# A change to a kernel

A Trainium2 kernel in raw Bass. Each change is traced through the code before it is run; then its result is given, and at the end why.

## The inputs

From the reference program:

~~~python
D_MODEL = 1024
BATCH = 1
SEQ = 1024
DEPTH = 1
DEC_BATCH = 8
DEC_SEQ = 4
PAST_LEN = 1024
PAGE_SIZE = 128
HEAD_DIM = 64
A_HEADS = 8
A_KV_HEADS = 2
A_GROUP = A_HEADS // A_KV_HEADS
IDX_HEADS = 8
IDX_DIM = 64
TOPK_MAX = 256
B_HEADS = 4
N_GROUPS = 3
DILATED_GROUPS = ((128, 1), (512, 4), (2048, 16))
MEM_TOKENS = 256
MEM_HEADS = 4
D_FF = ((8 * D_MODEL // 3 + 255) // 256) * 256
ROPE_THETA = 10000.0
RMS_EPS = 1e-6
BLOCK_Q = 128
A_Q = A_HEADS * HEAD_DIM
A_KV = A_KV_HEADS * HEAD_DIM
IDX_Q = IDX_HEADS * IDX_DIM
B_W = B_HEADS * HEAD_DIM
MEM_W = MEM_HEADS * HEAD_DIM
IN_SPLITS = (A_Q, A_KV, A_KV, IDX_Q, IDX_DIM, IDX_HEADS) + (B_W,) * (3 * N_GROUPS) + (D_MODEL, D_MODEL)
D_IN = sum(IN_SPLITS)
SPLIT_OFFSETS = tuple(int(c) for c in np.cumsum(IN_SPLITS)[:-1])
ATTN_SCALE = HEAD_DIM ** -0.5
IDX_SCALE = (IDX_HEADS * IDX_DIM) ** -0.5
kernel_name = "hybrid_dsa_dilated_gated_decoder_step"
~~~

The reference program's inputs, by name, type and shape:

~~~text
x_prompt: float32 [1, 1024, 1024]
x_sample: float32 [8, 4, 1024]
mem_prompt: float32 [1, 256, 1024]
cache_attn_kv: float32 [1, 80, 128, 2, 2, 64]
cache_idx_k: float32 [1, 80, 128, 64]
cache_win1_kv: float32 [1, 8, 128, 2, 4, 64]
cache_win2_kv: float32 [1, 8, 512, 2, 4, 64]
cache_win3_kv: float32 [1, 8, 1024, 2, 4, 64]
cache_mem_kv: float32 [1, 8, 256, 2, 4, 64]
page_table: int32 [8, 8]
g_mix: float32 [1, 1024]
w_in: float32 [1, 1024, 5704]
w_br_a: float32 [1, 512, 1024]
w_br_b: float32 [1, 256, 1024]
w_out: float32 [1, 1024, 1024]
g_mem: float32 [1, 1024]
w_mem_q: float32 [1, 1024, 256]
w_mem_kv: float32 [1, 1024, 512]
w_mem_o: float32 [1, 256, 1024]
g_ffn: float32 [1, 1024]
w_ffn_in: float32 [1, 1024, 5632]
w_ffn_out: float32 [1, 2816, 1024]
g_final: float32 [1024]
~~~

## The kernel

This version passes the check below. Parts that the changes do not touch are left out, as marked.

~~~python
import numpy as np
import concourse.bass as bass
from concourse import mybir
from contextlib import ExitStack
F32 = mybir.dt.float32
F32R = mybir.dt.float32r
I32 = mybir.dt.int32
ALU = mybir.AluOpType
ACT = mybir.ActivationFunctionType
AX = mybir.AxisListType.X
P = 128
D = 1024
KC = D // P
SEQ = 1024
NT = SEQ // P
# ... lines 16 to 23 left out
HD = 64
AH, AKV = 8, 2
# ... lines 26 to 31 left out
TOPK = 256
# ... lines 33 to 56 left out
SEL_TILES = list(range(TOPK // P, NT))
# ... lines 58 to 75 left out
SEL_OFF = {}
_o = 0
for _i in SEL_TILES:
    SEL_OFF[_i] = _o
    _o += (_i + 1) * P
SEL_OFF["s"] = _o
NKS = PAST + NS
SEL_COLS = _o + NKS
# ... lines 84 to 117 left out
def alloc(nc, ctx):
    def sb(name, shape, dt=F32):
        return ctx.enter_context(nc.sbuf_tensor(name, shape, dt))
# ... lines 121 to 123 left out
    def sem(name):
        handles.append(nc.alloc_semaphore(name))
        return handles[-1]
    ctx.callback(lambda: (nc.clear_and_free_semaphores(handles), nc.all_engine_barrier()))
    return sb, ps, sem
def project_and_select(nc, d, sel, spare):
    ctx = ExitStack()
    with ctx:
        sb, ps, sem = alloc(nc, ctx)
# ... lines 133 to 140 left out
        ident = sb("ident1", [P, P])
# ... lines 142 to 144 left out
        tri = spare
# ... lines 146 to 181 left out
        s_const = sem("s_const")
# ... lines 183 to 210 left out
        s_row = sem("s_row")
# ... lines 212 to 268 left out
        def rows(i):
# ... lines 270 to 318 left out
        with nc.Block() as block:
            @block.sync
            def _(sp):
# ... lines 322 to 378 left out
                sp.dma_start(rope[:, :, :], d["rope"].rearrange("(i p) c -> p i c", p=P)).then_inc(s_const, 16)
                sp.dma_start(tri[:, :], d["tri_idx"]).then_inc(s_const, 16)
                sp.dma_start(new_idx[:, :], d["new_idx"]).then_inc(s_const, 16)
                sp.dma_start(row_sel[:, :, :], d["row_sel"].rearrange("p (a c) -> p a c", a=2)).then_inc(s_const, 16)
# ... lines 383 to 396 left out
                for u in range(2):
                    sp.dma_start(w_rows[:, u:u + 1], zw[u].unsqueeze(1)).then_inc(s_row, 16)
                    sp.dma_start(qis_row[:, u, :], d["z_qi"].rearrange("(u b) (h e) -> u (b h) e", u=2, e=HD)[u]).then_inc(s_row, 16)
# ... lines 400 to 420 left out
            def _(act):
# ... lines 422 to 558 left out
                for s in range(FIRST_STEP[NIDX], len(STEPS)):
# ... lines 560 to 588 left out
                    if SUM_AT <= s < SUM_AT + 3:
# ... lines 590 to 592 left out
                        act.activation(sel[0:NS, o:o + THIRD], pt[0:NS, 1, 0:THIRD], ACT.Copy).then_inc(s_scs, 1)
# ... lines 594 to 610 left out
            def _(pool):
# ... lines 612 to 617 left out
                done = [0]
                def rotate(s):
# ... lines 620 to 635 left out
                    pool.wait_ge(s_pool, done[0])
# ... lines 637 to 644 left out
                pool.wait_ge(s_const, 16 * 4)
# ... lines 646 to 686 left out
            def _(dve):
# ... lines 688 to 741 left out
                def best(group, rnd):
                    arrays = [(NS, SEL_OFF["s"], NKS) if key == "s" else (P, SEL_OFF[key], (key + 1) * P) for key in group]
                    for u, (r, o, n) in enumerate(arrays):
                        if rnd:
                            dve.wait_ge(s_rep, taken[0] - len(group) + 1 + u)
                        dve.max(out=m8[0:r, u, :], in_=sel[0:r, o:o + n]).then_inc(s_max, 1)
# ... lines 748 to 756 left out
                dve.wait_ge(s_const, 16 * 4)
                for p in range(EARLY):
                    weigh(p)
                dve.wait_ge(s_row, 64)
# ... lines 761 to 813 left out
            def _(pe):
# ... lines 815 to 884 left out
                def turn_sample():
                    pe.wait_ge(s_row, 64)
# ... lines 887 to 997 left out
BR, OR = 16, 5
# ... lines 999 to 1015 left out
def attend_window(nc, d, km_t, vm):
    ctx = ExitStack()
    with ctx:
        sb, ps, sem = alloc(nc, ctx)
        ident = sb("ident2", [P, P])
# ... lines 1021 to 1027 left out
        p_t = ps("p_t", [P, 2, 512])
        p_o = ps("p_o", [P, 512])
# ... lines 1030 to 1052 left out
        s_exp = sem("w_exp")
# ... lines 1054 to 1056 left out
        s_pv = sem("w_pv")
# ... lines 1058 to 1069 left out
        with nc.Block() as block:
            @block.sync
            def _(sp):
                sp.dma_start(ident[:, :], d["ident"]).then_inc(s_ident, 16)
                for j in range(NB_J):
# ... lines 1075 to 1081 left out
                    if j >= BR:
                        sp.wait_ge(s_pv, j - BR + 2)
# ... lines 1084 to 1093 left out
            def _(act):
# ... lines 1095 to 1099 left out
                def exp(j):
                    act.wait_ge(s_sm, j + 1)
                    u, w = j % 3, width(j) // BH
                    for h in range(BH):
                        e = act.activation(probs[:, u, h * w:(h + 1) * w], probs[:, u, h * w:(h + 1) * w], ACT.Exp, scale=-1.0,
                                           bias=ob_row[:, j % OR, 256 + h:257 + h], accum_out=ob_row[:, j % OR, 260 + h:261 + h])
                    e.then_inc(s_exp, 1)
                def take_probs(j):
                    act.wait_ge(s_pt, j + 1)
                    if j >= 2:
                        act.wait_ge(s_pv, j - 1)
                    act.activation(probs_t[:, j % 2, 0:512], p_t[:, 0, 0:512], ACT.Copy).then_inc(s_ptA, 1)
# ... lines 1112 to 1119 left out
            def _(pool):
# ... lines 1121 to 1125 left out
                def store_block(j):
                    g, u = B_JOBS[j]
                    pool.wait_ge(s_oev, j + 1)
                    pool.wait_ge(s_exp, j + 1)
# ... lines 1130 to 1136 left out
            def _(dve):
# ... lines 1138 to 1153 left out
                def take_probs(j):
# ... lines 1155 to 1158 left out
                    if j >= 2:
                        dve.wait_ge(s_pv, j - 1)
                    dve.tensor_copy(probs_t[:, j % 2, 512:w], p_t[:, 1, 0:w - 512]).then_inc(s_ptD, 1)
                def take_block(j):
                    dve.wait_ge(s_pv, j + 1)
                    if j >= OR:
                        dve.wait_ge(s_ob[j % OR], stored_b[j - OR])
                    dve.tensor_copy(ob_row[:, j % OR, 0:256], p_o[:, 0:256]).then_inc(s_oev, 1)
                def take_side(j):
                    kind, a, b = SIDE[j]
                    dve.wait_ge(s_pv, j + 1)
# ... lines 1170 to 1188 left out
            def _(pe):
# ... lines 1190 to 1210 left out
                def turn_probs(j):
                    pe.wait_ge(s_exp, j + 1)
# ... lines 1213 to 1216 left out
                    for c in range(width(j) // P):
                        m = pe.transpose(p_t[:, c // 4, c % 4 * P:(c % 4 + 1) * P], probs[:, j % 3, c * P:(c + 1) * P], ident[:, :])
                    m.then_inc(s_pt, 1)
                def side(j):
# ... lines 1221 to 1223 left out
                    if kind == "m":
                        pe.wait_ge(s_min, 16)
                        for i in range(2):
                            pe.transpose(p_o[:, 256 + i * P:256 + (i + 1) * P], m_in[:, i, a * P:(a + 1) * P], ident[:, :])
# ... lines 1228 to 1232 left out
                    else:
                        for i in range(2):
                            pe.transpose(p_o[:, 256 + i * P:256 + (i + 1) * P], k_row[:, i, a * P:(a + 1) * P], ident[:, :])
                def values(j):
# ... lines 1237 to 1248 left out
                    for h in range(BH):
                        for n, v in enumerate(slots):
                            m = pe.matmul(p_o[:, h * HD:(h + 1) * HD], probs_t[:, j % 2, c * P:(c + 1) * P],
                                          b_row[:, v, 512 + h * HD:512 + (h + 1) * HD], start=(n == 0), stop=(n == len(slots) - 1))
                            c += 1
                    m.then_inc(s_pv, 1)
                pe.wait_ge(s_ident, 16)
                for it in range(LAST):
                    for j in turns[it]:
                        turn(j)
                    if it < NB_J:
                        logits(it)
                    if 0 <= it - 2 < NB_J:
# ... lines 1262 to 1296 stand in the diff
        AUX[done + 3].append(("f", i, 0))
        AUX[done + 4].append(("g", i, 0))
    return first
FIRST_AUX = fill_aux()
TURN_KINDS_A = ("tri", "q", "k", "b", "d", "w")
TURN_KINDS_D = ("q", "k", "n", "e")
TURN_ORDER = [t for jobs in [FIRST_AUX] + AUX for t in jobs if t[0] not in ("max", "f", "g")]
TURN_AT = {t: n for n, t in enumerate(TURN_ORDER)}
TAKEN_A = [sum(t[0] in TURN_KINDS_A for t in TURN_ORDER[:n + 1]) for n in range(len(TURN_ORDER))]
TAKEN_D = [sum(t[0] in TURN_KINDS_D for t in TURN_ORDER[:n + 1]) for n in range(len(TURN_ORDER))]
def attend_sparse(nc, d, sel, oa, kv_pages, early):
    ctx = ExitStack()
    with ctx:
        sb, ps, sem = alloc(nc, ctx)
        ident = sb("ident_a", [P, P])
        ident_r = sb("ident_ar", [P, P], F32R)
        cur = sb("cur_a", [P, P])
# ... lines 1314 to 1320 stand in the diff
        k_hi = sb("k_hi", [P, AKV, SEQ], F32R)
        k_lo = sb("k_lo", [P, AKV, SEQ], F32R)
        bias_t = sb("bias_t", [P, 2, NT, P], F32R)
        e_t = sb("e_t", [P, NE, 512])
        e_sum = sb("e_sum", [P, 2, AKV, 512])
        ones = sb("ones_a", [P, 32])
        unused = sb("unused_a", [P, 2, 512])
        nm_row = sb("nm_row", [P, 2, HD + AH])
        nm_two = sb("nm_two", [P, 2, AH])
        o_n = sb("o_n", [P, 512])
        den = sb("den_a", [P, AKV, P])
        rden = sb("rden_a", [P, AKV, 4])
# ... lines 1333 to 1335 left out
        p_o = ps("pa_o", [P, 2, 512])
        p_m = ps("pa_m", [P, 2, 512])
        p_t = ps("pa_t", [P, 2, 512])
        s_const = sem("a_const")
        s_set = sem("a_set")
        s_idr = sem("a_idr")
        s_first = sem("a_first")
        s_pages = sem("a_pages")
# ... lines 1344 to 1351 stand in the diff
        s_qm = sem("a_qm")
        s_mx = sem("a_mx")
        s_mxD = sem("a_mxD")
        s_nm = sem("a_nm")
        s_sc = sem("a_sc")
        s_exp = sem("a_exp")
        s_pv = sem("a_pv")
        s_sum = sem("a_sum")
        s_on = sem("a_on")
# ... lines 1361 to 1397 stand in the diff
                sp.dma_start(early["ident"][:, :], d["ident"]).then_inc(s_early, 16)
                sp.dma_start(early["hmask"][:, :], d["head_mask"]).then_inc(s_early, 16)
                sp.dma_start(early["row_exp"][:, :, :], d["row_exp"].rearrange("r (u c) -> r u c", u=2)).then_inc(s_early, 16)
                sp.dma_start(early["q_row"][:, :, :], d["z_qa"].rearrange("r c -> (r c)").rearrange("(u p e) -> p u e", u=2, e=HD)).then_inc(s_early, 16)
                sp.dma_start(early["k_new"][:, :], new[:, 512:640]).then_inc(s_early, 16)
                sp.wait_ge(s_set, 1)
# ... lines 1404 to 1407 left out
            def _(act):
                def take(t):
# ... lines 1410 to 1412 left out
                    n = TURN_AT[t]
                    act.wait_ge(s_turn, n + 1)
                    src = p_t[:, n % 2, :].rearrange("p (a c) -> p a c", c=P)
                    if kind == "tri":
                        out, src = tri_t[:, :], p_t[:, n % 2, 0:P]
                    elif kind == "q":
                        if i >= 3:
                            act.wait_ge(s_sc, UNITS_TO[i - 2])
# ... lines 1421 to 1424 left out
                    elif kind == "d":
                        if i:
                            act.wait_ge(s_turn, TURN_AT[("e", i - 1, 0)] + 1)
                        out, src = den[:, :, :], src[:, 0:AKV, :]
                    elif kind == "w":
                        if i:
# ... lines 1431 to 1439 stand in the diff
                    act.wait_ge(s_sc, k + 1)
                    if k >= NE:
                        act.wait_ge(s_pv, k - NE + 1)
                        act.wait_ge(s_sum, ADD_NO[k - NE] if k - NE in ADD_NO else ADD_NO[k - NE + 2])
                    act.activation(e_t[:, k % NE, :], p_s[:, k % 2, :], ACT.Exp, scale=ATT_SCALE).then_inc(s_exp, 1)
                def out_high(i):
                    act.wait_ge(s_on, i + 1)
                    src, x = out_rows(o_n[:, :], i)
                    act.activation(oa[0][:, :, x], src, ACT.Copy).then_inc(s_ohi, 1)
                act.wait_ge(s_const, 32)
# ... lines 1450 to 1452 left out
                for k in range(len(AUX)):
                    if k < NU:
# ... lines 1455 to 1461 left out
            def _(pool):
                def copy_hi(i, g):
                    pool.wait_ge(s_tA, TAKEN_A[TURN_AT[("q", i, g)]])
                    if i >= 3:
                        pool.wait_ge(s_sc, UNITS_TO[i - 2])
# ... lines 1467 to 1471 left out
                    pool.dma_start(dst[b, 0:keep, :], d["cache_win"][g][b, have - keep:have, :]).then_inc(s_win, 16)
                def add(k):
                    i, g, c = UNITS[k]
                    if k not in ADD_NO:
                        return
                    if c <= 1 and i >= 2:
# ... lines 1478 to 1486 stand in the diff
                pool.memset(ones[:, :], 1.0)
                pool.memset(early["v_new"][:, :], 0.0)
                pool.memset(nm_row[:, :, 0:HD], 0.0).then_inc(s_set, 1)
                pool.wait_ge(s_set, 1)
                for g in range(3):
                    keep = d["new_win_sample"][g].shape[1] - DS
                    new = d["z_b"][g][SEQ:T, :].rearrange("(b t) c -> b t c", t=DS)
                    pool.dma_start(d["new_win_sample"][g][:, keep:keep + DS, :], new[:, :, 256:768]).then_inc(s_win, 16)
                def queries(t):
# ... lines 1496 to 1501 left out
                for t in FIRST_AUX:
                    queries(t)
                for k in range(NU):
                    for t in AUX[k]:
                        queries(t)
                    if k >= 1:
                        add(k - 1)
                add(NU - 1)
                pool.wait_ge(s_win, 16 * 3 * (DB + 1))
            @block.vector
            def _(dve):
                def take(t):
                    kind, i, c = t
                    n = TURN_AT[t]
                    if kind not in TURN_KINDS_D:
                        return
# ... lines 1518 to 1523 stand in the diff
                        dve.tensor_tensor(q_m[HD:HD + AH, i % 3, :, :], p_t[HD:HD + AH, n % 2, 0:P].unsqueeze(1).broadcast_to([AH, AH, P]),
                                          ident[HD:HD + AH, HD:HD + AH].unsqueeze(2).broadcast_to([AH, AH, P]), ALU.mult).then_inc(s_tD, 1)
                        return
                    dve.wait_ge(s_tA, TAKEN_A[n])
                    if kind == "q":
                        lo = q_st[HD:P, i % 3, 4 * c:4 * c + 4, :]
                        dve.tensor_tensor(lo, src[HD:P, :, :], lo.bitcast(F32), ALU.subtract).then_inc(s_tD, 1)
                    else:
                        x = slice(i * P, (i + 1) * P)
                        dve.tensor_tensor(k_lo[0:HD, :, x], src[0:HD, 0:2, :], k_hi[0:HD, :, x].bitcast(F32), ALU.subtract).then_inc(s_tD, 1)
                def out_whole(i):
                    dve.wait_ge(s_tA, TAKEN_A[TURN_AT[("w", i, 0)]])
                    dve.wait_ge(s_pv, UNITS_TO[i + 1])
                    if i:
                        dve.wait_ge(s_olo, i)
                    dve.tensor_tensor(o_n[:, :], p_o[:, i % 2, :], wide[:, :], ALU.mult).then_inc(s_on, 1)
                def out_low(i):
                    dve.wait_ge(s_ohi, i + 1)
# ... lines 1542 to 1559 stand in the diff
                dve.wait_ge(s_const, 32)
                dve.tensor_copy(first[:, P:2 * P], cur[:, :]).then_inc(s_first, 1)
                dve.wait_ge(s_first, 1)
                for jobs in [FIRST_AUX] + AUX:
                    for t in jobs:
                        if t[0] == "max":
# ... lines 1566 to 1573 left out
            def _(pe):
                def turn(t):
                    kind, i, c = t
                    n = TURN_AT[t]
                    if n >= 2:
                        if TAKEN_A[n - 2]:
                            pe.wait_ge(s_tA, TAKEN_A[n - 2])
                        if TAKEN_D[n - 2]:
                            pe.wait_ge(s_tD, TAKEN_D[n - 2])
# ... lines 1583 to 1604 stand in the diff
                        for g in range(AKV):
                            m = pe.transpose(p_t[:, n % 2, g * P:(g + 1) * P], den[:, g, :], ident[:, :])
                    elif kind == "w":
                        pe.wait_ge(s_tD, TAKEN_D[TURN_AT[("e", i, 0)]])
                        for h in range(4):
                            for g in range(AKV):
# ... lines 1611 to 1633 stand in the diff
                            pe.wait_ge(s_mxD, x - 1)
                        pe.matmul(p_m[:, x % 2, 0:w], q_st[:, i % 3, h, :], k_hi[:, h // 4, 512 * c:512 * c + w], start=True, stop=True).then_inc(s_mx, 1)
                def scores(k):
                    i, g, c = UNITS[k]
                    if k == 0:
                        pe.wait_ge(s_idr, 1)
                        pe.wait_ge(s_first, 1)
                    if k == UNITS_TO[i]:
                        pe.wait_ge(s_tA, ready_A(i))
                        pe.wait_ge(s_tD, ready_D(i))
                        pe.wait_ge(s_qm, 2 * (i + 1))
                    if k >= 2:
                        pe.wait_ge(s_exp, k - 1)
                    out = p_s[:, k % 2, :]
                    x = slice(c * P, (c + 1) * P)
# ... lines 1649 to 1669 stand in the diff
                        maxes(t[1], t[2])
                    else:
                        turn(t)
                for k in range(len(AUX)):
                    if k < NU:
                        scores(k)
                    if k % 2 and 0 <= k - 3 < NU:
# ... lines 1677 to 1682 left out
def attend_sample_a(nc, d, sel, oa, ob, kv_pages, spare, early):
    ctx = ExitStack()
    with ctx:
        sb, ps, sem = alloc(nc, ctx)
        ident, hmask, row_exp, q_row, k_new, v_new, pages = (early[x] for x in ("ident", "hmask", "row_exp", "q_row", "k_new", "v_new", "pages"))
# ... lines 1688 to 1706 left out
        p_o = ps("p_o3", [P, 512])
        p_t = ps("p_t3", [P, 2, 512])
# ... lines 1709 to 1727 left out
        s_exp = sem("b_exp")
        s_pt = sem("b_pt")
        s_ptev = sem("b_ptev")
        s_pv = sem("b_pv")
# ... lines 1732 to 1744 left out
        with nc.Block() as block:
            @block.sync
            def _(sp):
                for half in range(2):
                    x = slice(HALF * half, HALF * (half + 1))
# ... lines 1750 to 1760 left out
                by_pair = o_row[:, :].rearrange("r (h g e) -> r h g e", h=4, g=AKV)
                for g in range(AKV):
                    sp.dma_start(by_pair[:, :, g, :], d["o_s"][:, 256 * g:256 * g + 256].rearrange("r (h e) -> r h e", h=4)).then_inc(s_orow, 16)
            @block.scalar
            def _(act):
                act.activation(ob[0][:, :, SEQ:T], spare[:, 0:2 * NS].rearrange("p (c r) -> p c r", c=2), ACT.Copy).then_inc(s_obs, 1)
# ... lines 1767 to 1769 left out
                def keys(b):
# ... lines 1771 to 1775 left out
                def rest_high(i):
                    act.wait_ge(s_ct, i + 1)
                    act.activation(ob[0][:, :, i * P:(i + 1) * P], p_t[:, i % 2, 0:256].rearrange("p (a c) -> p a c", a=2), ACT.Copy).then_inc(s_chi, 1)
                def weights(u):
                    act.wait_ge(s_sm, u + 1)
                    act.activation(probs[:, 0:NKS], probs[:, 0:NKS], ACT.Exp, scale=-1.0, bias=st[:, u, 0:1],
                                   accum_out=st[:, u, 1:2]).then_inc(s_exp, 1)
                    for c in range(3):
                        w = min(4, 9 - 4 * c)
                        act.wait_ge(s_pt, 3 * u + c + 1)
                        act.activation(probs_t[:, 4 * c:4 * c + w, :], p_t[:, c % 2, 0:w * P].rearrange("p (a c) -> p a c", c=P),
                                       ACT.Copy).then_inc(s_ptev, 1)
                def shares(half):
                    x = slice(HALF * half, HALF * (half + 1))
                    act.wait_ge(s_diff, half + 1)
                    act.activation(ex[:, :, x, :], ex[:, :, x, :], ACT.Exp).then_inc(s_ex, 1)
                for u in range(2):
                    for b in (range(6) if u == 0 else range(6, DB)):
                        keys(b)
# ... lines 1795 to 1802 left out
                act.activation(oa[0][:, :, SEQ:T], p_n[:, 0:4 * NS].rearrange("p (a c) -> p a c", a=4), ACT.Copy).then_inc(s_ohi, 1)
            @block.gpsimd
            def _(pool):
                pool.memset(probs[:, NKS:9 * P], 0.0).then_inc(s_pad, 1)
                x = slice(HALF, NT)
# ... lines 1808 to 1817 left out
            def _(dve):
# ... lines 1819 to 1823 left out
                for u in range(2):
                    for g in range(AKV):
                        q = dve.tensor_scalar(q_exp[:, u, g * HD:(g + 1) * HD], q_row[:, u, :], hmask[:, g:g + 1], None, ALU.mult)
                q.then_inc(s_qexp, 1)
                def shares(half):
                    x = slice(HALF * half, HALF * (half + 1))
# ... lines 1830 to 1853 left out
                def out(u):
                    dve.wait_ge(s_exp, u + 1)
                    chain(dve.reciprocal(st[:, u, 2:3], st[:, u, 1:2]))
                    chain(dve.tensor_scalar(st[:, u, 3:5], hmask[:, 0:2], st[:, u, 2:3], None, ALU.mult))
                    dve.wait_ge(s_pv, 4 * u + 4)
                    chain(dve.tensor_scalar(o_half[:, u, 0, :], p_o[:, 0:HD], st[:, u, 3:4], None, ALU.mult))
                    dve.scalar_tensor_tensor(out=o_half[:, u, 1, :], in0=p_o[:, HD:P], scalar=st[:, u, 4:5], in1=o_half[:, u, 0, :],
# ... lines 1861 to 1886 left out
            def _(pe):
# ... lines 1888 to 1912 left out
                def bias_and_new(u):
                    if u:
                        pe.wait_ge(s_sm, 1)
                    bias = sel[0:NS, SEL_OFF["s"]:SEL_OFF["s"] + NKS]
# ... lines 1917 to 1931 left out
                def values(u):
                    for c in range(3):
                        pe.wait_ge(s_exp, u + 1)
# ... lines 1935 to 1945 left out
                    for k in range(9):
                        for b in range(4):
# ... lines 1948 to 1950 left out
                            if k == 8:
                                m.then_inc(s_pv, 1)
# ... lines 1953 to 1975 left out
class InverseRoot:
    def __init__(self, name, sem, inv, p_sum, p_inv, ones, ident, st):
        self.inv, self.p_sum, self.p_inv, self.ones, self.ident, self.st = inv, p_sum, p_inv, ones, ident, st
        self.s_sum, self.s_mean, self.s_root, self.s_col, self.s_wide, self.s_inv = (sem(f"{name}_{x}") for x in ("sum", "mn", "root", "col", "wide", "inv"))
    def tensor_sum(self, pe, more=(), from_tile=TILES):
# ... lines 1981 to 1986 left out
        m.then_inc(self.s_sum, 1)
# ... lines 1988 to 1999 left out
    def vector_mean(self, dve):
        dve.wait_ge(self.s_sum, 1)
# ... lines 2002 to 2017 left out
def merge(nc, d, oa, ob, h_t, n, inv, w_first, gains):
    ctx = ExitStack()
    with ctx:
        sb, ps, sem = alloc(nc, ctx)
        ident = sb("ident6", [P, P])
# ... lines 2023 to 2032 left out
        s_const = sem("e_const")
# ... lines 2034 to 2055 left out
        with nc.Block() as block:
            @block.sync
            def _(sp):
# ... lines 2059 to 2084 left out
                sp.dma_start(ident[:, :], d["ident"]).then_inc(s_const, 16)
# ... lines 2086 to 2185 left out
            def _(pe):
                def turn_x(i):
                    r = NS if i == NT else P
                    if i == 0:
                        pe.wait_ge(s_const, 16)
# ... lines 2191 to 2197 left out
                for s, (m, t) in enumerate(steps):
# ... lines 2199 to 2209 left out
                    parts = [(oa, 0, 4, 0), (ob, 4, 6, 1)] if m < KC else [(n, 0, KC, 0)]
# ... lines 2211 to 2221 left out
def attend_mem(nc, d, km_t, vm, h_t, n, inv_in, inv_out, w_first, w_first_r, gains, kept):
    ctx = ExitStack()
    with ctx:
        sb, ps, sem = alloc(nc, ctx)
        ident = sb("ident7", [P, P])
        ones = sb("ones7", [P, 2])
# ... lines 2228 to 2249 left out
        p_t = ps("p_t7", [P, 2, 512])
        p_o = ps("p_o7", [P, 512])
        p_x = ps("p_x7", [P, 512])
        s_const = sem("f_const")
# ... lines 2254 to 2256 left out
        s_q = sem("f_q")
# ... lines 2258 to 2260 left out
        s_k = [sem(f"f_k{u}") for u in range(2)]
        s_v = sem("f_v")
# ... lines 2263 to 2279 left out
        s_nm = sem("f_nm")
        s_exp = sem("f_exp")
# ... lines 2282 to 2284 left out
        s_pv = sem("f_pv")
        s_rd = sem("f_rd")
        s_row = sem("f_row")
# ... lines 2288 to 2300 left out
        root = InverseRoot("f_n", sem, inv_in, p_x, [p_t[:, 0, :], p_t[:, 1, :]], ones, ident, sb("root7", [P, 3, TILES]))
# ... lines 2302 to 2310 left out
        with nc.Block() as block:
            @block.sync
            def _(sp):
                sp.dma_start(ident[:, :], d["ident"]).then_inc(s_const, 16)
                sp.dma_start(ones[:, :], d["ones"][:, 0:2]).then_inc(s_const, 16)
                for b in range(DB):
# ... lines 2317 to 2319 left out
                    sp.dma_start(k_in[:, b % 2, :, :], src[:, :, 0:256]).then_inc(s_k[b % 2], 16)
                    sp.dma_start(v_s[:, b, :, :], src[:, :, 256:512]).then_inc(s_v, 16)
# ... lines 2322 to 2330 left out
            def _(act):
                def split_hi(f):
                    u = f % 2
                    if f >= 2:
                        act.wait_ge(s_w[u], 16)
                        act.wait_ge(s_q, NQ)
# ... lines 2337 to 2349 left out
                for b in range(DB):
# ... lines 2351 to 2353 left out
                    act.activation(k_t[:, b % 2, :], p_t[:, b % 2, :], ACT.Copy).then_inc(s_ktev, 1)
# ... lines 2355 to 2357 left out
                act.activation(probs_s[:, :], p_x[:, 256:512], ACT.Exp, scale=ATT_SCALE, bias=st[:, 1:2], accum_out=st[:, 2:3]).then_inc(s_se, 1)
# ... lines 2359 to 2368 left out
                for it in range(LAST):
                    i = it - 2
                    if 0 <= i < NT:
                        act.wait_ge(s_pt, i + 1)
                        if i >= 2:
                            act.wait_ge(s_pv, i - 1)
                        act.activation(probs_t[:, i % 2, 0:512], p_t[:, 0, :], ACT.Copy).then_inc(s_ptA, 1)
                    i = it - 1
                    if 0 <= i < NT:
                        act.wait_ge(s_nm, i + 1)
# ... lines 2379 to 2383 left out
                        e.then_inc(s_exp, 1)
# ... lines 2385 to 2422 left out
            def _(dve):
# ... lines 2424 to 2435 left out
                def queries(s):
                    t, c = THIRDS[s // 2], s % 2
                    x = slice(t * THIRD, (t + 1) * THIRD)
                    dve.wait_ge(s_q, s + 1)
# ... lines 2440 to 2474 left out
                for it in range(LAST):
                    i = it - 3
                    if 0 <= i < NT:
                        dve.wait_ge(s_pv, i + 1)
# ... lines 2479 to 2482 left out
                        dve.tensor_tensor(om_row[:, i % 2, :].rearrange("p (h e) -> p h e", h=BH), p_o[:, 0:256].rearrange("p (h e) -> p h e", h=BH),
                                          den[:, i % 4, :].unsqueeze(2).broadcast_to([P, BH, HD]), ALU.mult).then_inc(s_row, 1)
                    i = it - 2
                    if 0 <= i < NT:
                        dve.wait_ge(s_pt, i + 1)
                        if i >= 2:
                            dve.wait_ge(s_pv, i - 1)
                        dve.tensor_copy(probs_t[:, i % 2, 512:1024], p_t[:, 1, :]).then_inc(s_ptD, 1)
                    i = it
                    if i < NT:
                        dve.wait_ge(s_qk, i + 1)
                        if i >= 2:
                            dve.wait_ge(s_exp, i - 1)
# ... lines 2496 to 2498 left out
                        dve.tensor_scalar(top[:, i % 2, :], rden[:, i % 2, :], -ATT_SCALE, None, ALU.mult).then_inc(s_nm, 1)
# ... lines 2500 to 2526 left out
            def _(pe):
                def turn_mem(b):
                    pe.wait_ge(s_k[b % 2], 16 * (b // 2 + 1))
# ... lines 2530 to 2556 left out
                def mem_values():
                    pe.wait_ge(s_sptev, 1)
                    pe.wait_ge(s_v, 16 * DB)
# ... lines 2560 to 2565 left out
                for s in range(NQ):
# ... lines 2567 to 2569 left out
                    for k in range(KC):
# ... lines 2571 to 2578 left out
                        if k == KC - 1:
                            m.then_inc(s_q, 1)
# ... lines 2581 to 2590 left out
                    if s == 0:
                        pe.wait_ge(s_const, 32)
# ... lines 2593 to 2595 left out
                for it in range(LAST):
                    i = it
                    if i < NT:
                        pe.wait_ge(s_qev, NQ if i else 4)
                        if i >= 2:
                            pe.wait_ge(s_exp, i - 1)
# ... lines 2602 to 2732 left out
def feed_forward(nc, d, h_t, n, n_raw, inv, w_first, w_first_r, gains, products):
    ctx = ExitStack()
    with ctx:
        sb, ps, sem = alloc(nc, ctx)
        ident = sb("ident8", [P, P])
        ones = sb("ones8", [P, 2])
# ... lines 2739 to 2747 left out
        p_t = ps("p_t8", [P, 2, 512])
        root = InverseRoot("g_r", sem, inv, p_t[:, 0, :], [p_t[:, 1, :], p_t[:, 0, :]], ones, ident, sb("root8", [P, 3, TILES]))
        s_id, s_const = sem("g_id"), sem("g_const")
# ... lines 2751 to 3268 left out
def run_phases(nc, d):
    d["g_s"] = nc.dram_tensor("g_s", (DFF, T), F32).ap()
    with ExitStack() as outer:
        def on(stack, name, shape, dt=F32, side="left"):
            return stack.enter_context(nc.sbuf_tensor(name, shape, dt, side=side))
        with ExitStack() as mixers:
            with ExitStack() as choice:
                sel = on(choice, "sel", [P, SEL_COLS], side="right")
# ... lines 3277 to 3359 left out
~~~

## The check

Each version is built for the chip and then run in the instruction-level simulator with its race detector on. The run must end, and the outputs must be finite and agree with the reference within bounds. A version can fail by a data race, a semaphore race, a deadlock, NaN or inf, wrong values, a read of memory that it has not written, or a refusal by the build. The simulator fills memory that was never written with NaN and refuses most reads of bytes that still belong to an earlier tile.

## Change 1, to the kernel above

~~~diff
--- before.py
+++ after.py
@@ -1262,35 +1262,37 @@
                         turn_probs(it - 2)
                     if 0 <= it - 3 < NB_J:
                         values(it - 3)
-UNITS = [(i, g, c) for i in range(NT) for c in range(i + 1) for g in range(AKV)]
+TILE = tuple(reversed(range(NT)))
+KS = 5
+UNITS = [(i, g, c) for i in range(NT) for c in range(TILE[i] + 1) for g in range(AKV)]
 NU = len(UNITS)
 UNITS_TO = [sum(1 for u in UNITS if u[0] < i) for i in range(NT + 1)]
 NE = 6
-ADDS = [k for k, (i, g, c) in enumerate(UNITS) if (i == 0 or c) and not c == NT - 1]
+ADDS = [k for k, (i, g, c) in enumerate(UNITS) if c]
 ADD_NO = {k: n + 1 for n, k in enumerate(ADDS)}
 ADDS_TO = [sum(1 for k in ADDS if k < UNITS_TO[i]) for i in range(NT + 1)]
-MAXES = [(i, h, c) for i in range(NT) for h in range(AH) for c in range((i + 4) // 4)]
+MAXES = [(i, h, c) for i in range(NT) for h in range(AH) for c in range((TILE[i] + 4) // 4)]
 MAX_AT = {m: x for x, m in enumerate(MAXES)}
 AUX = [[] for _ in range(NU + 8)]
 def fill_aux():
-    first = [("tri", 0, 0)]
-    for i in range(2):
-        first += [("q", i, 0), ("q", i, 1), ("k", i, 0)]
-    first += [("max", 0, h) for h in range(AH)] + [("n", 0, 0)]
+    def ahead(i):
+        bias = [("b", i, c) for c in range((TILE[i] + 4) // 4)] if TILE[i] in SEL_TILES else []
+        return bias + [("max", i, h) for h in range(AH)] + [("n", i, 0)]
+    first = [("k", t, 0) for t in range(NT // 2)] + [("q", 0, 0), ("q", 0, 1)] + [("k", t, 0) for t in range(NT // 2, NT)]
+    first += ahead(0) + [("q", 1, 0), ("q", 1, 1), ("tri", 0, 0)]
+    small = NT - len(SEL_TILES)
     for i in range(NT):
-        jobs = []
-        if i + 1 < NT:
-            if i + 1 in SEL_TILES:
-                jobs += [("b", i + 1, c) for c in range((i + 5) // 4)]
-            jobs += [("max", i + 1, h) for h in range(AH)] + [("n", i + 1, 0)]
+        jobs = ahead(i + 1) if i + 1 < NT - small else []
         if i + 2 < NT:
-            jobs += [("q", i + 2, 0), ("q", i + 2, 1), ("k", i + 2, 0)]
+            jobs += [("q", i + 2, 0), ("q", i + 2, 1)]
+            if i + 2 >= NT - small:
+                jobs += ahead(i + 2)
         a, b = UNITS_TO[i], UNITS_TO[i + 1]
         span = max(1, b - a - 1)
         for x, job in enumerate(jobs):
             AUX[a + min(b - a - 1, x * span // len(jobs))].append(job)
     for i in range(NT):
-        done = UNITS_TO[i + 1] - 1 + (4 if i < NT - 1 else 2)
+        done = UNITS_TO[i + 1] - 1 + (4 if i < NT - 1 else 3)
         AUX[done].append(("d", i, 0))
         AUX[done + 1].append(("e", i, 0))
         AUX[done + 2].append(("w", i, 0))
@@ -1314,7 +1316,7 @@
         first = sb("first_a", [P, 2 * P])
         tri_t = sb("tri_t", [P, P], F32R)
         a_q = sb("a_q", [P, 2, AH, 2, HD])
-        a_k = sb("a_k", [P, 2, AKV, 2, HD])
+        a_k = sb("a_k", [P, KS, AKV, 2, HD])
         v_a = sb("v_a", [P, NT, AKV * HD])
         q_st = sb("q_st", [P, 3, AH, P], F32R)
         q_m = sb("q_m", [P, 3, AH, P], F32R)
@@ -1344,8 +1346,9 @@
         s_kv = sem("a_kv")
         s_early = sem("a_early")
         s_win = sem("a_win")
-        s_row = [sem(f"a_row{u}") for u in range(2)]
-        s_v = [sem(f"a_v{u}") for u in range(2)]
+        s_q = [sem(f"a_q{u}") for u in range(2)]
+        s_k = [sem(f"a_k{u}") for u in range(KS)]
+        s_v = sem("a_v")
         s_turn = sem("a_turn")
         s_tA = sem("a_tA")
         s_tD = sem("a_tD")
@@ -1361,37 +1364,46 @@
         s_ohi = sem("a_ohi")
         s_olo = sem("a_olo")
         def masked(i, c):
-            return i in SEL_TILES or c == i
+            return TILE[i] in SEL_TILES or c == TILE[i]
         def out_rows(x, i):
-            return x.rearrange("p (h c) -> p h c", c=P), slice(i * P, (i + 1) * P)
+            return x.rearrange("p (h c) -> p h c", c=P), slice(TILE[i] * P, (TILE[i] + 1) * P)
         def ready_A(i):
-            return max(TAKEN_A[TURN_AT[t]] for t in TURN_ORDER if t[1] <= i and t[0] in ("tri", "q", "k", "b"))
+            return max(TAKEN_A[TURN_AT[t]] for t in TURN_ORDER if t[0] in ("tri", "k") or t[1] <= i and t[0] in ("q", "b"))
         def ready_D(i):
-            return max(TAKEN_D[TURN_AT[t]] for t in TURN_ORDER if t[1] <= i and t[0] in ("q", "k", "n"))
+            return max(TAKEN_D[TURN_AT[t]] for t in TURN_ORDER if t[0] == "k" or t[1] <= i and t[0] in ("q", "n"))
         with nc.Block() as block:
             @block.sync
             def _(sp):
-                def load_tile(i):
+                def load_queries(i):
                     if i >= 2:
-                        sp.wait_ge(s_turn, TURN_AT[("k", i - 2, 0)] + 1)
-                    rows = d["z_a"][i * P:(i + 1) * P, :]
+                        sp.wait_ge(s_turn, TURN_AT[("q", i - 2, 1)] + 1)
+                    rows = d["z_a"][TILE[i] * P:(TILE[i] + 1) * P, :]
                     queries = rows[:, 0:512].rearrange("p (h e) -> p h e", h=AH)
-                    keys = rows[:, 512:640].rearrange("p (g e) -> p g e", g=AKV)
                     for c in range(2):
-                        sp.dma_start(a_q[:, i % 2, :, c, :], queries).then_inc(s_row[i % 2], 16)
-                        sp.dma_start(a_k[:, i % 2, :, c, :], keys).then_inc(s_row[i % 2], 16)
-                    sp.dma_start(v_a[:, i, :], rows[:, 640:768]).then_inc(s_v[i % 2], 16)
+                        sp.dma_start(a_q[:, i % 2, :, c, :], queries).then_inc(s_q[i % 2], 16)
+                def load_keys(t):
+                    if t >= KS:
+                        sp.wait_ge(s_turn, TURN_AT[("k", t - KS, 0)] + 1)
+                    keys = d["z_a"][t * P:(t + 1) * P, 512:640].rearrange("p (g e) -> p g e", g=AKV)
+                    for c in range(2):
+                        sp.dma_start(a_k[:, t % KS, :, c, :], keys).then_inc(s_k[t % KS], 16)
                 def load_page(q):
                     pg = sp.value_load(pages[0:1, q:q + 1], min_val=0, max_val=d["n_phys"] - 1)
                     sp.dma_start(kv_pages[:, q // NPG, q % NPG, :], d["cache_attn_kv"][bass.ds(pg, 1), :, :].rearrange("a p c -> (a p) c")).then_inc(s_kv, 16)
+                sp.dma_start(ident[:, :], d["ident"]).then_inc(s_const, 16)
                 sp.dma_start(cur[:, :], d["att_mask"][:, P:2 * P]).then_inc(s_const, 16)
-                sp.dma_start(ident[:, :], d["ident"]).then_inc(s_const, 16)
-                load_tile(0)
-                load_tile(1)
+                for t in range(KS):
+                    load_keys(t)
+                    if t == 1:
+                        load_queries(0)
+                for t in range(KS, NT):
+                    load_keys(t)
+                sp.dma_start(v_a[:, :, :], d["z_a"][0:SEQ, 640:768].rearrange("(i p) c -> p i c", p=P)).then_inc(s_v, 16)
+                load_queries(1)
                 sp.dma_start(pages[:, :], d["page_table"].rearrange("b j -> (b j)").unsqueeze(0)).then_inc(s_pages, 16)
                 sp.wait_ge(s_pages, 16)
                 for i in range(2, NT):
-                    load_tile(i)
+                    load_queries(i)
                     for q in range(PAGED * NPG * (i - 2) // (NT - 2), PAGED * NPG * (i - 1) // (NT - 2)):
                         load_page(q)
                 new = d["z_a"][SEQ:T, :]
@@ -1431,9 +1443,9 @@
                             act.wait_ge(s_on, i)
                         out, src = wide[:, :], p_t[:, n % 2, :]
                     else:
-                        if i >= 4:
+                        if i >= 2:
                             act.wait_ge(s_sc, UNITS_TO[i - 1])
-                        w = min(4, i + 1 - 4 * c)
+                        w = min(4, TILE[i] + 1 - 4 * c)
                         out, src = bias_t[:, i % 2, 4 * c:4 * c + w, :], src[:, 0:w, :]
                     act.activation(out, src, ACT.Copy).then_inc(s_tA, 1)
                 def exp(k):
@@ -1478,9 +1490,6 @@
                         pool.wait_ge(s_turn, TURN_AT[("d", i - 2, 0)] + 1)
                     pool.wait_ge(s_exp, k + 1)
                     out, e = e_sum[:, i % 2, g, :], e_t[:, k % NE, :]
-                    if i == 0:
-                        pool.tensor_copy(out, e).then_inc(s_sum, 1)
-                        return
                     if c >= 2:
                         pool.wait_ge(s_sum, ADD_NO[k - 2])
                     pool.tensor_tensor(out, e_t[:, (k - 2) % NE, :] if c == 1 else out, e, ALU.add).then_inc(s_sum, 1)
@@ -1518,6 +1527,8 @@
                     dve.wait_ge(s_turn, n + 1)
                     src = p_t[:, n % 2, :].rearrange("p (a c) -> p a c", c=P)
                     if kind == "e":
+                        if i:
+                            dve.wait_ge(s_turn, TURN_AT[("w", i - 1, 0)] + 1)
                         dve.reciprocal(rden[:, :, :], src[:, 0:AKV, 0:P:32]).then_inc(s_tD, 1)
                         return
                     if kind == "n":
@@ -1542,18 +1553,19 @@
                     src, x = out_rows(o_n[:, :], i)
                     dve.tensor_tensor(oa[1][:, :, x], src, oa[0][:, :, x].bitcast(F32), ALU.subtract).then_inc(s_olo, 1)
                 def row_max(i, h):
-                    n = (i + 1) * P
-                    for c in range((i + 4) // 4):
+                    t = TILE[i]
+                    n = (t + 1) * P
+                    for c in range((t + 4) // 4):
                         x = MAX_AT[(i, h, c)]
                         w = min(512, n - 512 * c)
-                        bias = sel[:, SEL_OFF[i] + 512 * c:SEL_OFF[i] + 512 * c + w] if i in SEL_TILES else first[:, 2 * P - n:2 * P]
+                        bias = sel[:, SEL_OFF[t] + 512 * c:SEL_OFF[t] + 512 * c + w] if t in SEL_TILES else first[:, 2 * P - n:2 * P]
                         out = nm_two[:, i % 2, h:h + 1] if c else nm_row[:, i % 2, HD + h:HD + h + 1]
                         dve.wait_ge(s_mx, x + 1)
                         dve.tensor_tensor_reduce(out=unused[:, x % 2, 0:w], in0=p_m[:, x % 2, 0:w], in1=bias, scale=-1.0, scalar=3.0e38,
                                                  op0=ALU.add, op1=ALU.min, accum_out=out).then_inc(s_mxD, 1)
                     if h == AH - 1:
                         dve.wait_ge(s_mxD, x + 1)
-                        if i >= 4:
+                        if t >= 4:
                             dve.tensor_tensor(nm_row[:, i % 2, HD:HD + AH], nm_row[:, i % 2, HD:HD + AH], nm_two[:, i % 2, :], ALU.min).then_inc(s_nm, 1)
                 dve.memset(k_lo[HD:HD + AH, :, :].bitcast(F32), 1.0)
                 dve.memset(first[:, 0:P], 0.0)
@@ -1583,22 +1595,23 @@
                     if kind == "tri":
                         m = pe.transpose(p_t[:, n % 2, 0:P], cur[:, :], ident[:, :])
                     elif kind == "q":
-                        pe.wait_ge(s_row[i % 2], 64 * (i // 2 + 1))
+                        pe.wait_ge(s_q[i % 2], 32 * (i // 2 + 1))
                         for h in range(4):
                             m = pe.transpose(p_t[:, n % 2, h * P:(h + 1) * P], a_q[:, i % 2, 4 * c + h, :, :].rearrange("p a e -> p (a e)"), ident[:, :])
                     elif kind == "k":
+                        pe.wait_ge(s_k[i % KS], 32 * (i // KS + 1))
                         for g in range(AKV):
-                            m = pe.transpose(p_t[:, n % 2, g * P:(g + 1) * P], a_k[:, i % 2, g, :, :].rearrange("p a e -> p (a e)"), ident[:, :])
+                            m = pe.transpose(p_t[:, n % 2, g * P:(g + 1) * P], a_k[:, i % KS, g, :, :].rearrange("p a e -> p (a e)"), ident[:, :])
                     elif kind == "b":
-                        for x in range(min(4, i + 1 - 4 * c)):
-                            o = SEL_OFF[i] + (4 * c + x) * P
+                        for x in range(min(4, TILE[i] + 1 - 4 * c)):
+                            o = SEL_OFF[TILE[i]] + (4 * c + x) * P
                             m = pe.transpose(p_t[:, n % 2, x * P:(x + 1) * P], sel[:, o:o + P], ident[:, :])
                     elif kind == "n":
                         if i == 0:
                             pe.wait_ge(s_set, 1)
-                        pe.wait_ge(s_mxD, MAX_AT[(i, AH - 1, 0)] + (i + 4) // 4)
-                        if i >= 4:
-                            pe.wait_ge(s_nm, i - 3)
+                        pe.wait_ge(s_mxD, MAX_AT[(i, AH - 1, 0)] + (TILE[i] + 4) // 4)
+                        if TILE[i] >= 4:
+                            pe.wait_ge(s_nm, i + 1)
                         m = pe.transpose(p_t[0:HD + AH, n % 2, 0:P], nm_row[:, i % 2, :], ident[:, :])
                     elif kind == "e":
                         pe.wait_ge(s_tA, TAKEN_A[TURN_AT[("d", i, 0)]])
@@ -1611,23 +1624,24 @@
                                 m = pe.matmul(p_t[g * HD:(g + 1) * HD, n % 2, h * P:(h + 1) * P],
                                               rden[:, g, h:h + 1].broadcast_to([P, HD]), ident[:, :], start=True, stop=True)
                     else:
-                        pe.wait_ge(s_sum, ADDS_TO[i + 1])
-                        parts = [e_sum[:, i % 2, :, :]]
-                        if i == NT - 1:
-                            pe.wait_ge(s_exp, NU)
-                            parts.append(e_t[:, (NU - 2) % NE:(NU - 2) % NE + 2, :])
+                        if TILE[i]:
+                            pe.wait_ge(s_sum, ADDS_TO[i + 1])
+                            x = e_sum[:, i % 2, :, :]
+                        else:
+                            pe.wait_ge(s_exp, UNITS_TO[i + 1])
+                            x = e_t[:, UNITS_TO[i] % NE:UNITS_TO[i] % NE + 2, :]
                         for g in range(AKV):
-                            for x in parts:
-                                for h in range(4):
-                                    m = pe.matmul(p_t[32 * h:32 * h + 32, n % 2, g * P:(g + 1) * P], ones[:, :], x[:, g, h * P:(h + 1) * P],
-                                                  start=(x is parts[0]), stop=(x is parts[-1]))
+                            for h in range(4):
+                                m = pe.matmul(p_t[32 * h:32 * h + 32, n % 2, g * P:(g + 1) * P], ones[:, :], x[:, g, h * P:(h + 1) * P],
+                                              start=True, stop=True)
                     m.then_inc(s_turn, 1)
                 def maxes(i, h):
-                    n = (i + 1) * P
+                    n = (TILE[i] + 1) * P
                     if h == 0:
-                        pe.wait_ge(s_tA, TAKEN_A[TURN_AT[("k", i, 0)]])
-                        pe.wait_ge(s_tD, TAKEN_D[TURN_AT[("k", i, 0)]])
-                    for c in range((i + 4) // 4):
+                        need = max(TURN_AT[("q", i, 1)], TURN_AT[("k", TILE[i], 0)])
+                        pe.wait_ge(s_tA, TAKEN_A[need])
+                        pe.wait_ge(s_tD, TAKEN_D[need])
+                    for c in range((TILE[i] + 4) // 4):
                         x = MAX_AT[(i, h, c)]
                         w = min(512, n - 512 * c)
                         if x >= 2:
@@ -1649,21 +1663,19 @@
                     m = pe.matmul(out, k_hi[:, g, x], q_st[:, i % 3, 4 * g:4 * g + 4, :], start=True, stop=False)
                     m = pe.matmul(out, k_lo[0:HD + AH, g, x], q_m[0:HD + AH, i % 3, 4 * g:4 * g + 4, :], start=False, stop=not masked(i, c))
                     if masked(i, c):
-                        mask = bias_t[:, i % 2, c, :] if i in SEL_TILES else tri_t[:, :]
+                        mask = bias_t[:, i % 2, c, :] if TILE[i] in SEL_TILES else tri_t[:, :]
                         m = pe.matmul(out, ident_r[:, :], mask.unsqueeze(1).broadcast_to([P, 4, P]), start=False, stop=True)
                     m.then_inc(s_sc, 1)
                 def values(k):
                     i, _, c = UNITS[k]
                     pe.wait_ge(s_exp, k + AKV)
-                    if c == 0:
-                        pe.wait_ge(s_v[i % 2], 16 * (i // 2 + 1))
-                        if i >= 1:
-                            pe.wait_ge(s_v[(i - 1) % 2], 16 * ((i - 1) // 2 + 1))
-                        if i >= 2:
-                            pe.wait_ge(s_on, i - 1)
+                    if k == 0:
+                        pe.wait_ge(s_v, 16)
+                    if c == 0 and i >= 2:
+                        pe.wait_ge(s_on, i - 1)
                     for g in range(AKV):
                         e = slice(g * HD, (g + 1) * HD)
-                        pe.matmul(p_o[e, i % 2, :], v_a[:, c, e], e_t[:, (k + g) % NE, :], start=(c == 0), stop=(c == i)).then_inc(s_pv, 1)
+                        pe.matmul(p_o[e, i % 2, :], v_a[:, c, e], e_t[:, (k + g) % NE, :], start=(c == 0), stop=(c == TILE[i])).then_inc(s_pv, 1)
                 pe.wait_ge(s_const, 32)
                 for t in FIRST_AUX:
                     if t[0] == "max":
~~~

### Trace

1. The hunks in order.
   - Schedule tables: `TILE` reversed, `KS = 5`, `UNITS`, `ADDS`, `MAXES`, `fill_aux`, tail offset 2→3.
   - `a_k` goes from 2 to 5 slots.
   - `s_row[2]`, `s_v[2]` become `s_q[2]`, `s_k[5]`, `s_v`.
   - `masked`, `out_rows` go through `TILE`; `ready_A/D` now take every "k".
   - SP loads are split into queries and keys, with one `v_a` DMA.
   - ACT "b": the guard becomes `i >= 2`.
   - Pool `add` loses its copy for i = 0.
   - DVE "e" gains a wait; `row_max` is indexed by tile.
   - PE `turn`, `maxes`, `scores`, `values` are re-indexed; "d" gets a branch for tile 0.

2. Tables. TILE = 7..0, so group sizes are 16,14,12,10,8,6,4,2 and UNITS_TO = 0,16,30,42,52,60,66,70,72. AUX has 80 entries. `small` = 2. `ahead(1..5)` sits in groups 0..4; groups 4 and 5 also carry `ahead(6)` and `ahead(7)` after q6 and q7. Every i from 0 to 7 gets exactly one "n", eight "max" and two "q". The last epilogue has done = 71+3 = 74, so g(7) is at 78, inside 80.

3. Loads. SP issues ident, cur, keys 0 and 1, queries 0, keys 2..4. Keys 5 waits `TURN_AT[("k", 0, 0)] + 1` = 1. PE's first turn k0 needs `s_const` 32 and `s_k[0]` 32, all issued earlier, so k0 runs and frees slot 0. k5 then waits 64 on `s_k[0]`. The second pair of increments starts only after PE has passed 32, so no wait can be met by a mix. `s_q` is alike: queries 2 waits q(0,1), and q(2) waits 64. The waits are for full counts of both DMAs. No cycle: k4 and q0 are issued before SP blocks on k0.

4. `v_a` is one DMA, all 8 tiles, `s_v` 16. Removed with the old waits: the per-tile `s_v` waits. `if k == 0: pe.wait_ge(s_v, 16)` stands before the first values matmul on the in-order PE and covers all later ones.

5. Could a key tile be read before it is taken? Group 0 now needs keys 0..7. `maxes(0, 0)` waits up to the later of q(0,1) and k7, on both `s_tA` and `s_tD`. `scores(0)` waits `ready_A(0)`, which includes every "k" and "tri" (last of FIRST_AUX); `ready_D(0)` includes every "k" and n(0). All those turns precede scores(0) in PE order. For i = 5, n(5) is in group 4; for 6 and 7, in groups 4 and 5. No waited turn lies ahead of its waiter.

6. Three-slot `q_st`, `q_m`. q6 in group 4 takes slot 0, last used by group 3: ACT and Pool wait `s_sc` UNITS_TO[4] = 52, exactly the end of group 3. q7 waits 60, the end of group 4. The DVE write of `q_m` for n(6) waits only `s_turn`; the n(6) transpose is issued on PE after group 3's scores, and the Trainium skill's tensor page has matmuls complete in program order, so those reads are over.

7. Two-slot `nm_row` with the earlier maxes: max(6) overwrites slot 0, read by n(4). n(4) is in group 3, before max(6) on PE, and DVE waits `s_mx` before writing. Counts: `s_nm` is incremented for t ≥ 4, that is i = 0..3, so `i + 1` gives 1..4. n(6) needs only `s_mxD` at its last max, as one chunk suffices for tiles under 4. `nm_two` is written for c = 1 only where it is read.

8. Does `bias_t` survive? b(2) comes in group 1 at unit 16 and waits `s_sc` UNITS_TO[1] = 16: group 0 finished with slot 0. b(0) and b(1) write fresh slots. PE has issued scores up to 16 before AUX[16], so the wait can be met. Tiles 1 and 0 use `tri_t`, on the diagonal only.

9. Sums. ADDS now holds units with c ≥ 1. For c = 1 the add reads `e_t[(k - 2) % NE]` and e, initialising `e_sum`, so dropping the i = 0 copy leaves nothing unwritten. In `exp(k)`, k−6 is at most 65, so a c = 0 unit is never one of tile 0 and `ADD_NO[k - NE + 2]` exists and is the same group's c = 1. It needs add(k−4), which Pool reaches after exp(k−4): no cycle. Reuse of `e_sum` by group 6 waits d(4) at AUX 63, ahead of unit 68.

10. Tile 0's "d": waits `s_exp` 72 and reads `e_t[70 % 6 : ...]` = slots 4:6, both written by units 70 and 71, with no later exp to overwrite them. Each of the eight matmuls writes its own columns with start and stop; nothing accumulates across, so clearing the bits of a neighbour's quadrant is harmless.

11. Short last groups are the risk. d..g(5) are at 69..73, (6) at 73..77, (7) at 74..78. AUX[74] = e6, d7; 75 = w6, e7; 76 = f6, w7; 77 = g6, f7.
   - `den`: d7 waits e6's turn, earlier in the list.
   - `rden`: e7 overwrites what w6 reads; the added wait on `("w", i - 1, 0)` closes it, and w6 precedes e7.
   - `wide`: ACT w7 waits `s_on` 7; DVE f6 needs w6's take, not w7's.
   - `o_n`: f7 waits `s_olo` 7, from g6 before it; g6 waits `s_ohi` 7, which covers ACT's read.
   ACT's dispatch lines are left out; f or g may drive `out_high`, and either order can proceed.

12. Can `values` hang? values(70) is at k = 73 and waits `s_on` 6, that is f(5) at AUX 72. values(66) at k = 69 waits 5, f(4) at AUX 66. values(60) at 63 waits 4, f(3) at 58. Each is listed before. f(7) wants `s_pv` 72, supplied at k = 73.

13. `p_t` banks alternate under the generic TAKEN waits, `p_m` under `s_mxD`. `a_k` grows by 3 × 1024 = 3072 bytes per partition. The full SBUF total depends on left-out tensors (`kv_pages`' page count, the rest of `early`), so no total can be formed. Semaphores grow by 4.

14. Values: `out_rows`, `row_max`, the "b" offsets and `stop=(c == TILE[i])` all use the tile consistently; `q_st`, `p_o`, `nm_row` use the position i. `first[:, 2 * P - n:2 * P]` is used only for n = 128, 256.

15. No fault follows from the printed lines. The riskiest new access is `rden`'s rewrite by e7 beside w6, closed by the wait added on DVE. What remains is the unseen space total and left-out dispatch lines. The forecast is a pass.

Verdict before the run: it passes the check (chance of passing: 82 in 100).

### Result

The version passed the check. It also gave the right result on a Trainium2 chip.

## Why change 1 passed

A near version deadlocked:

~~~text
DeadlockException: Deadlock detected!
simulate(): machine quiescent with 9 timeline(s) still parked — deadlock:
  Core 0: DVE waits for an instruction of its own.
  Core 0: DVE is stuck at I-12024 (TensorTensor, kernel.py:1550): a_olo (Sem129) is 6 and must be >= 7. DVE I-12026 (TensorTensor, kernel.py:1554) would add 1, but comes 1 instruction after this wait, on the same engine; 1 more instruction would add to it.
  Core 0: ACT is stuck at I-11419 (Activation, kernel.py:1460): a_on (Sem127) is 7 and must be >= 8. DVE I-12024 (TensorTensor, kernel.py:1550) would add 1, but DVE is stuck at it.
[cut]
~~~

From that version to this one:

~~~diff
--- before.py
+++ after.py
@@ -1293,5 +1293,5 @@
             AUX[a + min(b - a - 1, x * span // len(jobs))].append(job)
     for i in range(NT):
-        done = UNITS_TO[i + 1] - 1 + (4 if i < NT - 1 else 2)
+        done = UNITS_TO[i + 1] - 1 + (4 if i < NT - 1 else 3)
         AUX[done].append(("d", i, 0))
         AUX[done + 1].append(("e", i, 0))
~~~

The place most easily broken is the epilogue of the last two groups, now only four and two units long. DVE issues in order, and `out_whole(7)` waits `s_olo` 7, a count that only `out_low(6)` completes. The rule, from the code: "g" of group 6 must come before "f" of group 7 in the AUX order.

With `UNITS_TO` 66, 70, 72, group 6 has done = 69 + 4 = 73, so f(6) is at 76 and g(6) at 77. With offset 3, group 7 has done = 71 + 3 = 74, so f(7) is also at 77. The loop over `i` appends group 6 first, so g(6) precedes f(7), and DVE can go on.

With offset 2, done was 73 for both groups: f(6), f(7) stood in AUX[76] and g(6), g(7) in AUX[77]. DVE then met f(7) first. That is the message: I-12024 needs `a_olo` 7 and finds 6, while I-12026, one instruction later on the same engine, would supply it. ACT's wait for `a_on` 8 only follows, since I-12024 raises it.

The older kernel also had offset 2, but its last group had 16 units: g(6) was at 55 + 4 + 4 = 63 and f(7) at 71 + 2 + 3 = 76.

The trace in hindsight. The forecast was right. Step 11 decided it: it placed g6 and f7 both in AUX[77], in that order, and named the `s_olo` 7 wait that g6 meets.

Step 10 has false words: "Each of the eight matmuls writes its own columns". The four `h` of one `g` share the columns `g * P:(g + 1) * P`; they differ in the partitions `32 * h:32 * h + 32`. Each thus owns a quadrant and column block, and the conclusion stands.

Steps 11 and 15 credit the wait added on DVE with closing `rden`. Since w6 is listed before e7, the `dve.wait_ge(s_turn, n + 1)` that stands just above it already covers w6; in this order the added wait never holds DVE, and the access is safe without it.

Step 11 guessed at left-out ACT dispatch lines ("either order can proceed"), and step 13 left the SBUF total open. The pass settles both for this build: the kernel fits and the dispatch goes through.

To carry over. When reordering shortens the last groups of a software-pipelined schedule, recompute each epilogue job's slot and check on the in-order engine that the job raising a semaphore (here g of one group) is listed before the next group's job that waits for it.
